# A change to a kernel

A Trainium2 kernel in raw Bass. Each change is traced through the code before it is run; then its result is given, and at the end why.

## The inputs

From the reference program:

~~~python
D_MODEL = 1024
BATCH = 1
SEQ = 256
DEPTH = 1
HEAD_DIM = 64
SWA_Q_HEADS = 8
SWA_KV_HEADS = 2
SWA_GROUP = SWA_Q_HEADS // SWA_KV_HEADS
WINDOW = 128
FOX_HEADS = 4
MLA_HEADS = 4
MLA_Q_RANK = 256
MLA_KV_RANK = 128
MLA_NOPE_DIM = 64
MLA_ROPE_DIM = 32
MLA_V_DIM = 64
ROPE_THETA = 10000.0
REL_BUCKETS = 32
REL_MAX_DIST = 128
D_FF = 2816
CONV_WIDTH = 3
Q_BLOCK = 128
EPS = 1e-6
NEG_INF = -1e30
SWA_WIDTH = SWA_Q_HEADS * HEAD_DIM
FOX_WIDTH = FOX_HEADS * HEAD_DIM
MLA_WIDTH = MLA_HEADS * MLA_V_DIM
MIX_WIDTH = SWA_WIDTH + FOX_WIDTH + MLA_WIDTH
SWA_COLS = (SWA_Q_HEADS + 2 * SWA_KV_HEADS) * HEAD_DIM
FOX_COLS = 3 * FOX_HEADS * HEAD_DIM + FOX_HEADS
MLA_COLS = MLA_Q_RANK + MLA_KV_RANK + MLA_ROPE_DIM
IN_COLS = SWA_COLS + FOX_COLS + MLA_COLS
MLA_QK_DIM = MLA_NOPE_DIM + MLA_ROPE_DIM
DEPTH_2 = 2
N_SB_HEADS = 8
N_MOBA_HEADS = 8
N_ATT_HEADS = N_SB_HEADS + N_MOBA_HEADS
ATT_W = N_ATT_HEADS * HEAD_DIM
SB_QBLOCK = 128
MOBA_BLOCK = 256
MOBA_TOPK = 3
NEG = -1e30
def setup_inputs(seed=0):
    out = dict(first_inputs(seed))
    for name, value in second_inputs(seed + 1).items():
        if name != "x":
            out[name + "_2"] = value
    return out
def setup_inputs(seed=0):
    import zlib
    import numpy as np
    out = dict(_drawn_inputs(seed))
    spreads = {}
    factors = {'swa_sinks': 3.27, 'conv_b': 2.961, 'ret_gn_2': 4.108}
    for name, (base, spread) in spreads.items():
        noise = np.random.default_rng([zlib.crc32(name.encode()), seed]).standard_normal(out[name].shape)
        drawn = base * np.exp(spread * noise) if base else spread * noise
        out[name] = __import__('jax').numpy.asarray(drawn.astype(out[name].dtype))
    for name, factor in factors.items():
        out[name] = (out[name] * factor).astype(out[name].dtype)
    return out
~~~

## The kernel

This version passes the check below. Parts that the changes do not touch are left out, as marked.

~~~python
import math
from contextlib import ExitStack
import concourse.bass as bass
import numpy as np
from concourse import mybir
F32 = mybir.dt.float32
F32R = mybir.dt.float32r
ACT = mybir.ActivationFunctionType
ALU = mybir.AluOpType
P = 128
S = 256
D = 1024
DT = D // P
# ... lines 14 to 18 left out
NEG = -1e30
HD = 64
# ... lines 21 to 28 left out
PHASES = [
    ("w_in", 9, DT, 2, 1), ("mla", 1, 1, 10, 1), ("w_out", 4, DT, 2, 1),
    ("up", 22, DT, 2, 1), ("down", 16, HALF, 1, 2),
    ("qkv", 12, DT, 2, 1), ("att_o", 4, DT, 2, 1), ("gu0", 22, DT, 2, 1), ("dn0", 16, HALF, 1, 2),
    ("ret_in", 24, DT, 2, 1), ("ret_o", 8, 2 * DT, 1, 1), ("gu1", 22, DT, 2, 1), ("dn1", 16, HALF, 1, 2),
]
MLA_UNITS = 4
ROW_CHUNKS = {"w_in": (7, 8), "qkv": range(8, 12), "ret_in": range(8, 16)}
class Phase:
    def __init__(self, name, n, kt, nb, per_unit, chunk0, unit0):
        self.name, self.n, self.kt, self.nb, self.per_unit = name, n, kt, nb, per_unit
        self.chunk0, self.unit0 = chunk0, unit0
        self.units = MLA_UNITS if name == "mla" else n // per_unit
    def size(self, c):
        if self.name == "w_in" and c == self.n - 1:
            return DT * P
        return self.kt * self.nb * P
    def row(self, c):
        return c in ROW_CHUNKS.get(self.name, ())
    def halves(self, c):
        n = self.size(c)
        if self.name == "mla":
            at = 2 * 3 * P
        else:
            at = n // 2 if n // P % 2 == 0 else (n // P + 1) // 2 * P
        return (0, at), (at, n)
def lay_out_phases():
    out, chunk, unit = {}, 0, 0
    for name, n, kt, nb, per in PHASES:
        ph = out[name] = Phase(name, n, kt, nb, per, chunk, unit)
# ... lines 59 to 61 left out
ORDER = list(PH.values())
CHUNKS = sum(ph.n for ph in ORDER)
def phase_of(chunk):
    for ph in ORDER:
# ... lines 66 to 68 left out
ADA_STEPS = [("w_in", 9, lambda c: int(c < 8) * (c % 2)), ("att1", 16, lambda c: int(c % 4 == 3)), ("down", 16, lambda c: c % 2),
# ... lines 70 to 72 left out
def ada_before(name, c):
    n = 0
    for at, steps_, f in ADA_STEPS:
        if at == name:
            return n + sum(f(i) for i in range(c))
        n += sum(f(i) for i in range(steps_))
# ... lines 79 to 81 left out
for _name, _n in [("pre", 8), ("qlat", 2), ("kvlat", 1), ("group", 8), ("post", 8), ("ffnpre", 8), ("conv_w", 132),
                  ("conv_b", 44), ("ffnpost", 8), ("norms2", 32), ("ada_b", 96), ("gn", 16), ("final", 8),
                  ("sinks", 8), ("fbias", 1), ("rel", 8)]:
    COLS[_name] = (sum(v[1] for v in COLS.values()), _n)
NCOLS = sum(v[1] for v in COLS.values())
# ... lines 87 to 89 left out
ARENA = 17152
# ... lines 91 to 97 left out
TAB1_AT = sum(n for _, n in ATT1[:ATT1.index(TAB1[0])])
TAB2_AT = sum(n for _, n in ATT2[:ATT2.index(TAB2[0])])
TAB3_AT = sum(n for _, n in RET[:RET.index(TAB3[0])])
class Step:
    def __init__(self, j, i=None):
        self.j, self.i = j, i
    def n(self, f):
        if self.i is None:
            return f(self.j)
        by = f(self.j + UNROLL) - f(self.j)
# ... lines 108 to 121 left out
NORM_GROUPS = [[8], [2, 1], [4, 2, 2], [8], [8], [8], [8], [8], [8], [8], [8]]
PRE, LATENT, GROUP, POST, FFNPRE, FFNPOST, L0, L0F, L1, L1F, FINAL = range(11)
SPLITS = [PRE, LATENT, GROUP, FFNPRE, L0, L0F, L1, L1F]
RESIDUALS = [POST, FFNPOST, FINAL]
def norm_tiles(norm):
    return sum(NORM_GROUPS[norm])
def scaled_before(norm):
    return sum(norm_tiles(i) for i in range(norm))
def tiles_before(norm):
    return sum(norm_tiles(i) for i in SPLITS if i < norm)
def x_before(norm):
    return sum(norm_tiles(i) for i in RESIDUALS if i < norm)
# ... lines 134 to 140 stand in the diff
        if k < at + n:
            return g
        at += n
HEADS1, HEADS2 = 16, 8
SB_HEADS, STICK = 8, 4
def build(nc, dram):
    ctx = ExitStack()
    with ctx:
        def sb(name, n, dt=F32, parts=P):
            return ctx.enter_context(nc.sbuf_tensor(name, [parts, n], dt))
        def sem(name):
            return ctx.enter_context(nc.semaphore(name))
# ... lines 153 to 155 left out
        h_hi, h_lo = sb("h_hi", DT * S, F32R), sb("h_lo", DT * S, F32R)
        hid_hi, hid_lo = sb("hid_hi", FT * S, F32R), sb("hid_lo", FT * S, F32R)
        x = sb("x", DT * S)
# ... lines 159 to 168 left out
        arena = sb("arena", ARENA)
        cond_silu = arena[:, ADA0 - D:ADA0]
        ada_raw = [arena[:, ADA0 + i * CHUNK:ADA0 + (i + 1) * CHUNK] for i in range(2)]
        def parts(table, end=ADA0 - D):
            at, out = 0, {}
            for name, n in table:
                out[name] = arena[:, at:at + n]
                at += n
            assert at <= end, (at, end)
# ... lines 178 to 181 left out
        band, onehot = arena[0:8, 4096:4096 + BAND], arena[0:BUCKETS + 1, 4096 + BAND:4096 + 2 * BAND]
        S_AT = sum(n for _, n in ATT1[:ATT1.index(("s", 1152))])
        lat_sq, lat_y = arena[:, S_AT:S_AT + 768], arena[:, S_AT + 768:S_AT + 1536]
        GATE_AT = sum(n for _, n in ATT1[:ATT1.index(("kn", 512))])
        gate_tmp = arena[0:4, GATE_AT:GATE_AT + 5 * S]
        a1["mixed"] = arena[:, 0:DT * S]
        def col(name, j, n=1, rows=P):
            o = COLS[name][0]
            return cols[0:rows, o + j:o + j + n]
        psum = [ctx.enter_context(nc.psum_tensor(f"psum{i}", [P, 512], F32)) for i in range(8)]
        lin, sco, tra, att = psum[0:2], psum[2:4], psum[4:6], psum[6:8]
        ssum, rbc = sco[0][:, 0:6], (sco[1][:, 0:S], sco[1][:, S:2 * S], tra[0][:, 0:S])
        x_in, cols_in, tab1_in, tab2_in, tab3_in = (sem(n) for n in ("x_in", "cols_in", "tab1_in", "tab2_in", "tab3_in"))
        onehot_in, ident_in, band_out, bias_in, y_out = sem("onehot_in"), sem("ident_in"), sem("band_out"), sem("bias_in"), sem("y_out")
        raw_in = [sem(f"raw_in{i}") for i in range(RAW_SLOTS)]
        hi_ready, split_ready, half_done = sem("hi_ready"), sem("split_ready"), sem("half_done")
        lin_free = [sem(f"lin_free{i}") for i in range(2)]
        mla_units = sem("mla_units")
        ada_in = [sem(f"ada_in{i}") for i in range(2)]
        ada_sum, ada_out, cond_in, cond_ready = (sem(n) for n in ("ada_sum", "ada_out", "cond_in", "cond_ready"))
        ones_filled, band_ps, band_ready = sem("ones_filled"), sem("band_ps"), sem("band_ready")
        sq_ready, ssum_ready, ms_ready, root_ready = sem("sq_ready"), sem("ssum_ready"), sem("ms_ready"), sem("root_ready")
        diag_ready, rbc_ready, t_ready = sem("diag_ready"), sem("rbc_ready"), sem("t_ready")
        hh_ready, h_tiles, x_tiles = sem("hh_ready"), sem("h_tiles"), sem("x_tiles")
        sq_added, busy_ready = sem("sq_added"), sem("busy_ready")
        dve_chain, act_chain = sem("dve_chain"), sem("act_chain")
        rot_ready, rot_done, f_in, f_ln, f_ready = (sem(n) for n in (
            "rot_ready", "rot_done", "f_in", "f_ln", "f_ready"))
        scores, scores_read, exps, probs, trans, trans_out, pv, att_out, o_hi, o_tiles = (sem(n) for n in (
            "scores", "scores_read", "exps", "probs", "trans", "trans_out", "pv", "att_out", "o_hi", "o_tiles"))
        z_ready, z_masked, z_ln, lm_ready, z_sum, z_sticks, stick = (sem(n) for n in (
            "z_ready", "z_masked", "z_ln", "lm_ready", "z_sum", "z_sticks", "stick"))
        conv_in, conv_tap, gelu_ready, hid_ready, hid_hh, hid_tiles = (sem(n) for n in (
            "conv_in", "conv_tap", "gelu_ready", "hid_ready", "hid_hh", "hid_tiles"))
        ret_rot, ret_s, ret_inner, v_centred, ret_o, ret_sq, ret_ssum, ret_ms, ret_root, ret_diag, ret_rbc = (
            sem(n) for n in ("ret_rot", "ret_s", "ret_inner", "v_centred", "ret_o", "ret_sq", "ret_ssum", "ret_ms",
                             "ret_root", "ret_diag", "ret_rbc"))
        ret_t, ret_y, ret_hh, ret_tiles = (sem(n) for n in ("ret_t", "ret_y", "ret_hh", "ret_tiles"))
# ... lines 220 to 231 left out
        def over(ap, n):
            return ap.unsqueeze(1).to_broadcast([ap.shape[0], n, ap.shape[1]])
# ... lines 234 to 237 left out
        NORM = {
            PRE: (x[:, :], e0["sq"], e0["y"], lambda k: col("pre", k), no_shift, hh, hl),
            LATENT: (a1["lat"], lat_sq, lat_y, lambda k: col("qlat", k) if k < 2 else col("kvlat", 0), no_shift, hid_hi, hid_lo),
            GROUP: (a1["mixed"], a1["bias"], arena[:, 4096:6144], lambda k: col("group", k), no_shift, hh, hl),
# ... lines 242 to 246 left out
        for i, layer, which in ((L0, 0, 0), (L0F, 0, 3), (L1, 1, 0), (L1F, 1, 3)):
# ... lines 248 to 253 left out
        for n in range(8):
# ... lines 255 to 257 left out
            heads1.append(dict(parts=[(half(a1["qa"], pair, h), half(a1["ka"], 0, h))], bias=(bias[:, P:S], bias),
                               sink=col("sinks", n), v=lambda kt, v=v, h=h: v[:, kt, HD * h:HD * h + HD], decay=None))
        mask = a1["mask"]
        for n in range(4):
            v = v3(a1["v_f"], 2)
            heads1.append(dict(parts=[(half(a1["qf"], n // 2, n % 2), half(a1["kf"], n // 2, n % 2))],
                               bias=(mask[:, 0:P], mask[:, P:384]), sink=None, decay=n,
                               v=lambda kt, v=v, n=n: v[:, kt, HD * n:HD * n + HD]))
        for n in range(4):
            v = v3(a1["v_m"], 2)
            rope = slice(ROPE * n, ROPE * n + ROPE)
            heads1.append(dict(parts=[(half(a1["qn"], n // 2, n % 2), half(a1["kn"], n // 2, n % 2)),
                                      (a1["qr"][rope, :], a1["kr"][rope, :])],
                               bias=(mask[:, 0:P], mask[:, P:384]), sink=None, decay=None,
                               v=lambda kt, v=v, n=n: v[:, kt, HD * n:HD * n + HD]))
        heads2 = []
        mask2, v2 = a2["mask"], v3(a2["v"], 2)
        for n in range(8, 16):
            heads2.append(dict(parts=[(half(a2["q"], n // 2, n % 2), half(a2["k"], n // 2, n % 2))],
                               bias=(mask2[:, 0:P], mask2[:, P:384]), sink=None, decay=None,
                               v=lambda kt, n=n: v2[:, kt, HD * n:HD * n + HD]))
# ... lines 279 to 288 left out
        def ret_head(first):
            return lambda c: (c - first) // 2 if c >= first and (c - first) % 2 == 0 and c < first + 2 * RET_H else None
# ... lines 291 to 293 left out
        at_rstd, at_spread = ret_head(14), ret_head(14)
        AT_T = {15: 0, 17: 1, 20: 2, 22: 3}
        AT_Y = {19: 0, 21: 1, 23: 2, 24: 3}
        def ret_bank(h):
            return (tra, att)[h % 2]
        ret_rbc_of = lambda h: sco[1][:, h % 2 * S:h % 2 * S + S]
# ... lines 300 to 311 stand in the diff
                    sp.wait_ge(ada_out, step.n(lambda c: f(c) - 1))
                sp.dma_start(ada_raw[slot], dram["ada"][bass.ds(step.n(lambda c: f(c) * P), P), :]).then_inc(ada_in[slot], 16)
            def weights_of(ph):
                def load(step):
                    chunk = ph.chunk0 + step.j
                    slot, n = chunk % RAW_SLOTS, ph.size(step.j)
                    if chunk >= RAW_SLOTS:
                        sp.wait_ge(split_ready, step.n(lambda c: 2 * (ph.chunk0 + c - RAW_SLOTS + 1)))
                    src = dram[ph.name][bass.ds(step.n(lambda c: c * P), P), 0:n]
                    sp.dma_start(raw[slot][:, 0:n], src).then_inc(raw_in[slot], 16)
                return load
            def phase(ph):
# ... lines 324 to 329 stand in the diff
            for ph in ORDER:
                if ph.name == "up":
                    sp.wait_ge(h_tiles, tiles_before(FFNPRE))
                    sp.dma_start(arena[:, TAB2_AT:TAB2_AT + dram["tab2"].shape[1]], dram["tab2"]).then_inc(tab2_in, 16)
                if ph.name == "gu0":
                    sp.wait_ge(o_tiles, 8)
                    sp.dma_start(arena[:, TAB3_AT:TAB3_AT + dram["tab3"].shape[1]], dram["tab3"]).then_inc(tab3_in, 16)
# ... lines 337 to 351 left out
            for k in (0, DT // 2):
                sp.wait_ge(x_tiles, x_before(FINAL) + k + DT // 2)
                cut = slice(k * S, (k + DT // 2) * S)
                sp.dma_start(dram["out"][:, cut], e0["y"][:, cut]).then_inc(y_out, 16)
            sp.wait_ge(y_out, 32)
        @block.gpsimd
        def _(pool):
            added = [0]
            def add_squares(i):
# ... lines 361 to 367 stand in the diff
                        nc.gpsimd.tensor_tensor(acc, acc, sq[:, k * S:(k + 1) * S], ALU.add).then_inc(sq_added, 1)
                        added[0] += 1
                    k0 += n
            add_squares(PRE)
            pool.wait_ge(band_ready, 1)
            pool.dma_start(dram["band"], band).then_inc(band_out, 16)
            pool.wait_ge(band_out, 16)
            pool.dma_start(dram["band_rows"], dram["band_repeat"]).then_inc(band_out, 16)
            pool.wait_ge(band_out, 32)
            pool.dma_start(v3(a1["bias"], 8), dram["band_skew"]).then_inc(bias_in, 16)
            for i in range(len(NORM_GROUPS)):
                if i != PRE:
                    add_squares(i)
        @block.scalar
        def _(act):
            chain = [0]
            def link(ins):
                chain[0] += 1
                ins.then_inc(act_chain, 1)
                act.wait_ge(act_chain, chain[0])
            def hi(chunk, step=None, ph=None):
                if chunk >= CHUNKS:
                    return
                of, c = phase_of(chunk)
                at = (lambda f: f(chunk)) if step is None else (lambda f: step.n(lambda c: f(ph.chunk0 + c + 1)))
                act.wait_ge(raw_in[chunk % RAW_SLOTS], at(lambda k: 16 * (k // RAW_SLOTS + 1)))
                for half, (a, b) in enumerate(of.halves(c)):
                    if chunk >= SPLIT_SLOTS:
                        before, cb = phase_of(chunk - SPLIT_SLOTS)
                        used = 1 if b <= before.halves(cb)[0][1] else 2
                        act.wait_ge(half_done, at(lambda k: 2 * (k - SPLIT_SLOTS) + used))
                    nc.scalar.activation(w_hi[chunk % SPLIT_SLOTS][:, a:b], raw[chunk % RAW_SLOTS][:, a:b], ACT.Copy)\
                        .then_inc(hi_ready, 1)
            def unit_ready(ph, step, f):
                act.wait_ge(half_done, step.n(lambda c: 2 * (ph.chunk0 + f(c) + 1)))
            def square(i, k=0, n=1, src=None):
                to, at = NORM[i][1], slice(k * S, (k + n) * S)
                nc.scalar.activation(to[:, at], NORM[i][0][:, at] if src is None else src, ACT.Square).then_inc(sq_ready, n)
            def root(i):
                n = 2 * len(NORM_GROUPS[i])
# ... lines 408 to 410 left out
            def round_h(i):
                _, _, tmp, _, shift, dst, _ = NORM[i]
                for k in range(norm_tiles(i)):
                    cut = slice(k * S, (k + 1) * S)
                    act.wait_ge(t_ready, scaled_before(i) + k + 1)
                    if shift(k) is None:
                        ins = nc.scalar.activation(dst[:, cut], tmp[:, cut], ACT.Copy)
                    else:
                        ins = nc.scalar.activation(dst[:, cut], tmp[:, cut], ACT.Identity, bias=shift(k))
                    ins.then_inc(hh_ready, 1)
            def square_residual(i, residual):
                for k in range(DT):
                    act.wait_ge(x_tiles, x_before(residual) + k + 1)
# ... lines 424 to 437 stand in the diff
            ph = PH["w_in"]
            dst = {0: [(a1["lat"][:, 0:512], 0, 512, 1.0)],
                   1: [(a1["lat"][:, 512:768], 0, 256, 1.0), (a1["kr"], 256, 512, 1.0)],
                   2: [(a1["qa"][:, 0:512], 0, 512, HD ** -0.5)], 3: [(a1["qa"][:, 512:1024], 0, 512, HD ** -0.5)],
                   4: [(a1["qf"], 0, 512, HD ** -0.5)], 5: [(a1["kf"], 0, 512, 1.0)],
                   6: [(a1["ka"], 0, 256, 1.0)], 7: [(a1["v_f"], 0, 512, 1.0)]}
            def leave_w_in(c):
                act.wait_ge(half_done, 2 * (c + 1))
                bank = lin[c % 2]
                if c == 0:
                    act.wait_ge(h_tiles, 8)
                if c == 6:
                    nc.scalar.activation(gate_tmp[:, 0:S], bank[0:4, S:2 * S], ACT.Identity, bias=col("fbias", 0, 1, 4))\
                        .then_inc(f_in, 1)
                if c == 8:
                    ins = nc.scalar.activation(v3(a1["v_a"], 2), v3(bank[:, :], 2)[:, :, 0:P], ACT.Copy)
                else:
                    for to, a, b, scale in dst[c]:
                        ins = nc.scalar.activation(to, bank[:, a:b], ACT.Copy, scale=scale)
                leave(ins, c)
            for c in range(ph.n):
                hi(ph.chunk0 + c + 1)
                if c:
                    leave_w_in(c - 1)
                if c == 3:
                    act.wait_ge(lin_free[0], 1)
                    act.wait_ge(lin_free[1], 1)
                    square(LATENT, 0, 3)
# ... lines 466 to 477 left out
            hi(PH["w_out"].chunk0)
# ... lines 479 to 481 left out
            for u, todo in enumerate([[(a1["qn"], 0, 512, qscale)],
# ... lines 483 to 489 left out
                else:
                    act.wait_ge(half_done, 2 * (PH["mla"].chunk0 + 1))
                for to, a, b, scale in todo:
                    ins = nc.scalar.activation(to, lin[(u0 + u) % 2][:, a:b], ACT.Copy, scale=scale)
                leave(ins, u0 + u)
            def exp_head(n, base, a, sink):
# ... lines 496 to 498 left out
                if sink is not None:
# ... lines 500 to 508 left out
            for n in range(HEADS1):
# ... lines 510 to 512 left out
                if n in (11, 13, 15):
                    k, many = {11: (0, 4), 13: (4, 1), 15: (5, 1)}[n]
                    act.wait_ge(att_out, k + many)
                    square(GROUP, k, many)
            copy_head(HEADS1 - 1, 0, a1)
            for k in (6, 7):
                act.wait_ge(att_out, k + 1)
                square(GROUP, k)
            root(GROUP)
            round_h(GROUP)
            def copy_units(ph, norm):
                per = ph.per_unit
                def leave_unit(step):
                    u = (step.j + 1) // per - 1
                    act.wait_ge(half_done, step.n(lambda c: 2 * (ph.chunk0 + c + 1)))
                    w = 512 // per
                    cut = bass.ds(step.n(lambda c: ((c + 1) // per - 1) * w), w)
                    bank = lin[(ph.unit0 + u) % 2][:, 0:w]
                    nc.scalar.activation(NORM[norm][1][:, cut], bank, ACT.Square).then_inc(sq_ready, w // S)
                    leave(nc.scalar.activation(e0["y"][:, cut], bank, ACT.Copy), ph.unit0 + u)
# ... lines 533 to 535 left out
            for c in range(ph.n):
                hi(ph.chunk0 + c + 1)
# ... lines 538 to 548 left out
            def conv_start(step):
                j = step.j - 1
                act.wait_ge(half_done, step.n(lambda c: 2 * (ph.chunk0 + c)))
# ... lines 552 to 566 left out
            def round_hid(step, lag, unit0=None):
                j = step.j - lag
                if unit0 is None:
# ... lines 570 to 574 left out
            def up_step(step):
                c = step.j
                if c < ph.n:
                    hi(ph.chunk0 + c + 1, step if step.i is not None else None, ph)
# ... lines 579 to 589 left out
            def down_step(step):
                hi(ph.chunk0 + step.j + 1, step if step.i is not None else None, ph)
# ... lines 592 to 600 left out
            def qkv_unit(c):
                act.wait_ge(half_done, 2 * (ph.chunk0 + c + 1))
                bank = lin[(ph.unit0 + c) % 2]
                if c == 0:
                    act.wait_ge(h_tiles, tiles_before(L0F))
                if c < 8:
                    to = a2["q" if c < 4 else "k"][:, c % 4 * 512:c % 4 * 512 + 512]
                    ins = nc.scalar.activation(to, bank[:, :], ACT.Copy, scale=HD ** -0.5 if c < 4 else 1.0)
                else:
                    to = v2[:, :, (c - 8) * S:(c - 7) * S]
                    ins = nc.scalar.activation(to, v3(bank[:, :], 2), ACT.Copy)
                leave(ins, ph.unit0 + c)
            for c in range(ph.n):
                hi(ph.chunk0 + c + 1)
# ... lines 615 to 620 left out
            def square_unit(ph, norm, unit, step=Step(0)):
                at = (lambda f: f(unit)) if step.i is None else (lambda f: step.n(lambda c: f(c // 2 - 2)))
                act.wait_ge(lin_free[(ph.unit0 + unit) % 2], at(lambda u: (ph.unit0 + u) // 2 + 1))
                w = DT // ph.units * S
                cut = bass.ds(at(lambda u: u * w), w)
                nc.scalar.activation(NORM[norm][1][:, cut], x[:, cut], ACT.Square).then_inc(sq_ready, w // S)
# ... lines 627 to 661 left out
            for c in range(ph.n):
                hi(ph.chunk0 + c + 1)
# ... lines 664 to 667 left out
            def swiglu(ph):
                def silu(step):
                    j = step.j - 1
                    act.wait_ge(half_done, step.n(lambda c: 2 * (ph.chunk0 + c)))
                    nc.scalar.activation(ff["g"][:, S * (j % 2):S * (j % 2) + S], lin[(ph.unit0 + j) % 2][:, 0:S], ACT.Silu)\
                        .then_inc(gelu_ready, 1)
                def step_(step):
                    hi(ph.chunk0 + step.j + 1, step if step.i is not None else None, ph)
# ... lines 676 to 681 left out
            def down(ph, norm):
                def one(step):
                    hi(ph.chunk0 + step.j + 1, step if step.i is not None else None, ph)
                    if step.j >= 4 and step.j % 2 == 0:
                        square_unit(ph, norm, step.j // 2 - 2, step)
                steps(act, ph.n, 4, 1, one)
                square_unit(ph, norm, DT - 2)
                square_unit(ph, norm, DT - 1)
# ... lines 690 to 696 left out
            def ret_unit(c):
                bank = lin[(ph.unit0 + c) % 2]
                act.wait_ge(half_done, 2 * (ph.chunk0 + c + 1))
                if c < 16:
                    j = c - 8
                    for r in range(2):
                        ins = nc.scalar.activation(v3(rt["v"], 2)[:, r, j * S:(j + 1) * S], bank[:, r * S:(r + 1) * S], ACT.Copy,
                                                   accum_out=v_sums[:, 4 * (j // 2) + 2 * r + j % 2:4 * (j // 2) + 2 * r + j % 2 + 1])
                else:
# ... lines 706 to 708 left out
                    ins = nc.scalar.activation(rt["g"][:, j % 4 * 512:(j % 4 + 1) * 512], bank[:, :], ACT.Silu)
# ... lines 710 to 722 left out
            for c in range(ph.n + 1):
                if c < ph.n:
                    hi(ph.chunk0 + c + 1)
                if c > 8:
                    ret_unit(c - 1)
                if at_squares(c) is not None:
                    ret_squares(at_squares(c))
                if at_rstd(c) is not None:
# ... lines 731 to 737 left out
            for c in range(ph.n):
                hi(ph.chunk0 + c + 1)
# ... lines 740 to 749 left out
        def _(pe):
            def three(out, w, hc, lc, start, stop):
                nc.tensor.matmul(out, w[0], hc, start=start, stop=False, skip_group_check=True)
                nc.tensor.matmul(out, w[0], lc, start=False, stop=False, skip_group_check=True)
                return nc.tensor.matmul(out, w[1], hc, start=False, stop=stop, skip_group_check=True)
# ... lines 755 to 758 left out
            def second_half(ph, step):
                pe.wait_ge(split_ready, step.n(lambda c: 2 * (ph.chunk0 + c) + 2))
            def by_feature(ph, step, first_tiles=None, rhs=None, k0=lambda c: 0):
                j = step.j
                f = lambda c: (c + ph.per_unit) // ph.per_unit - 1
                whi, wlo = weights(ph.chunk0 + j, step, ph)
                if j % ph.per_unit == 0:
                    unit_free(pe, ph, step, f)
                bank = lin[(ph.unit0 + f(j)) % 2]
# ... lines 768 to 787 stand in the diff
                unit_free(pe, ph, step, lambda c: c)
                bank = lin[(ph.unit0 + j) % 2]
                width = nb * P
                for r in range(2):
                    for k in range(ph.kt):
                        if r == 0 and k == ph.kt // 2:
                            second_half(ph, step)
                        w = slice(k * width, (k + 1) * width)
                        t = slice(k * S + r * P, k * S + r * P + P)
                        out = bank[:, r * S:r * S + width]
                        nc.tensor.matmul(out, h_hi[:, t], whi[:, w], start=k == 0, stop=False, skip_group_check=True)
                        nc.tensor.matmul(out, h_hi[:, t], wlo[:, w], start=False, stop=False, skip_group_check=True)
                        ins = nc.tensor.matmul(out, h_lo[:, t], whi[:, w], start=False, stop=k == ph.kt - 1,
                                               skip_group_check=True)
                        if r == 1 and k in (ph.kt // 2 - 1, ph.kt - 1):
                            ins.then_inc(half_done, 1)
            def keep_busy(n):
                for _ in range(n):
                    nc.tensor.matmul(tra[1][:, 0:S], busy[:, 0:P], busy[:, :], start=True, stop=True)
            def sums(i, wait=0):
# ... lines 808 to 818 stand in the diff
                                                   start=k == 0 and r == 0, stop=k == norm_tiles(i) - 1 and r == 1,
                                                   skip_group_check=True)
                    k0 += n
                ins.then_inc(ssum_ready, 1)
            def spread(i):
                for g in range(len(NORM_GROUPS[i])):
                    for r in range(2):
                        pe.wait_ge(diag_ready, 2 * (groups_before(i) + g) + r + 1)
# ... lines 827 to 846 stand in the diff
                    by_feature(ph, Step(c), (h_tiles, 0) if c == 0 else None)
                else:
                    by_row(ph, Step(c), 2 if c == 7 else 1)
                if c == 3:
                    sums(LATENT)
# ... lines 852 to 857 stand in the diff
            whi, wlo = weights(ph.chunk0, Step(0), ph)
            pe.wait_ge(h_tiles, tiles_before(GROUP))
            up, wide = 2 * 384, 384
            def latent(unit, at, out_cols, w0, tiles, width):
                for n, k in enumerate(tiles):
                    w = slice(w0 + n * width, w0 + n * width + P)
                    t = slice(k * S, (k + 1) * S)
                    ins = three(lin[(ph.unit0 + unit) % 2][:, at * S:(at + 1) * S], (whi[:, w], wlo[:, w]),
                                hid_hi[:, t], hid_lo[:, t], n == 0, n == len(tiles) - 1)
                return ins
            def latent_v(unit, at, r):
                t = slice(2 * S + r * P, 2 * S + r * P + P)
                w = slice(up + 2 * P, up + 4 * P)
                out = lin[(ph.unit0 + unit) % 2][:, at * S:(at + 1) * S]
                nc.tensor.matmul(out, hid_hi[:, t], whi[:, w], start=True, stop=False, skip_group_check=True)
                nc.tensor.matmul(out, hid_hi[:, t], wlo[:, w], start=False, stop=False, skip_group_check=True)
                return nc.tensor.matmul(out, hid_lo[:, t], whi[:, w], start=False, stop=True, skip_group_check=True)
            for u in range(MLA_UNITS):
# ... lines 876 to 879 left out
                elif u == 1:
                    latent(u, 0, None, 2 * P, (0, 1), wide).then_inc(half_done, 1)
                    second_half(ph, Step(0))
# ... lines 883 to 888 left out
                ins.then_inc(mla_units if u < MLA_UNITS - 1 else half_done, 1)
            units_done(pe, ph.unit0 + 2)
            rotate(1, a1["perm"], a1["qr"]).then_inc(rot_ready, 1)
            def score_head(n, base, head):
# ... lines 893 to 895 left out
                first, todo = True, []
                for q, k in head["parts"]:
                    todo.append((out[:, 0:P], q[:, 0:P], k[:, 0:P]))
                    todo.append((out[:, P:384], q[:, P:S], k))
                if head["decay"] is not None:
                    pick = ident[0:4, head["decay"]:head["decay"] + 1]
                    f, fneg = a1["f"][0:4, :], a1["fneg"][0:4, :]
                    for o, q, k in ((out[:, 0:P], slice(0, P), slice(0, P)), (out[:, P:384], slice(P, S), slice(0, S))):
                        n_k = k.stop - k.start
                        todo.append((o, f[:, q], pick.to_broadcast([4, n_k])))
                        todo.append((o, pick.to_broadcast([4, P]), fneg[:, k]))
                for m, (o, q, k) in enumerate(todo):
                    ins = nc.tensor.matmul(o, q, k, start=first, stop=m == len(todo) - 1, skip_group_check=True)
                    first = False
# ... lines 910 to 945 left out
            norm(GROUP)
            ph = PH["w_out"]
            for c in range(ph.n):
                by_feature(ph, Step(c), (h_tiles, tiles_before(GROUP)) if c == 0 else None)
            norm(POST)
            norm(FFNPRE, 50)
            def up_phase(name, i):
                ph = PH[name]
                by_feature(ph, Step(0), (h_tiles, tiles_before(i)))
                steps(pe, ph.n, 1, 1, lambda s: by_feature(ph, s) if s.i is not None or s.j else None)
            def down_phase(name, base):
                ph = PH[name]
                def one(step):
                    if step.i is None and step.j < 2:
                        pe.wait_ge(hid_tiles, base + HALF * (step.j + 1))
                    by_feature(ph, step, rhs=(hid_hi, hid_lo), k0=lambda c: HALF * (c % 2))
# ... lines 962 to 964 left out
            norm(FFNPOST)
            norm(L0, 50)
            ph = PH["qkv"]
            pe.wait_ge(tab2_in, 16)
# ... lines 969 to 997 left out
            def stick_values(n):
                pe.wait_ge(stick, n + 1)
                values(n, two(a2["pT"], n), lambda kt, n=n: v2[:, kt, HD * n:HD * n + HD], PAIRS1 + n // 2)
# ... lines 1001 to 1017 left out
            norm(L0F)
            up_phase("gu0", L0F)
            down_phase("dn0", FT)
            norm(L1)
            ph = PH["ret_in"]
            rv = v3(rt["v"], 2)
            def ret_scores(h):
# ... lines 1025 to 1028 left out
                for kt, (a, b) in enumerate(((0, S), (S, 384))):
                    for d in range(2):
                        t = (2 * h + d) * S
                        ins = nc.tensor.matmul(out[:, a:b], rt["k"][:, t + kt * P:t + kt * P + P], rt["q"][:, t + kt * P:t + S],
                                               start=kt == 0 and d == 0, stop=kt == 1 and d == 1, skip_group_check=True)
                ins.then_inc(ret_s, 1)
            def ret_values(h):
# ... lines 1036 to 1040 left out
                for f in range(4):
                    o = ret_bank(h)[f // 2][:, f % 2 * S:f % 2 * S + S]
                    v = slice(h * RET_DV + f * P, h * RET_DV + f * P + P)
# ... lines 1044 to 1063 left out
            for c in range(ph.n):
# ... lines 1065 to 1070 left out
                if at_spread(c) is not None:
                    ret_spread(at_spread(c))
                if at_values(c) is not None:
                    ret_values(at_values(c))
                if at_sums(c) is not None:
# ... lines 1076 to 1079 left out
            norm(L1F)
            up_phase("gu1", L1F)
            down_phase("dn1", 2 * FT)
            norm(FINAL)
        @block.vector
        def _(dve):
            chain = [0]
            def link(ins):
                chain[0] += 1
                ins.then_inc(dve_chain, 1)
                dve.wait_ge(dve_chain, chain[0])
            tt, stt, ts = nc.vector.tensor_tensor, nc.vector.scalar_tensor_tensor, nc.vector.tensor_scalar
            def lo(chunk, step=None, ph=None):
# ... lines 1093 to 1095 left out
                at = (lambda f: f(chunk)) if step is None else (lambda f: step.n(lambda c: f(ph.chunk0 + c + 1)))
                s = chunk % SPLIT_SLOTS
                for half, (a, b) in enumerate(of.halves(c)):
                    dve.wait_ge(hi_ready, at(lambda k: 2 * k + half + 1))
                    tt(w_lo[s][:, a:b], raw[chunk % RAW_SLOTS][:, a:b], w_hi[s][:, a:b].bitcast(F32), ALU.subtract)\
                        .then_inc(split_ready, 1)
            def rstd(i):
                sizes = NORM_GROUPS[i]
                n = 2 * len(sizes)
                dve.wait_ge(ssum_ready, i + 1)
                for g, nt in enumerate(sizes):
# ... lines 1107 to 1120 left out
            def scale_tile(i, k):
                src, _, tmp, gain_ = NORM[i][:4]
                cut = slice(k * S, (k + 1) * S)
                return stt(tmp[:, cut], src[:, cut], gain_(k), rbc[group_of(i, k)], ALU.mult, ALU.mult)
# ... lines 1125 to 1132 left out
            def norm_h(i):
                _, _, tmp, _, shift, hi_, lo_ = NORM[i]
                def rest_of(k):
                    cut = slice(k * S, (k + 1) * S)
                    dve.wait_ge(hh_ready, tiles_before(i) + k + 1)
                    if shift(k) is None:
                        ins = tt(lo_[:, cut], tmp[:, cut], hi_[:, cut].bitcast(F32), ALU.subtract)
                    else:
                        ins = stt(lo_[:, cut], tmp[:, cut], shift(k), hi_[:, cut].bitcast(F32), ALU.add, ALU.subtract)
# ... lines 1142 to 1144 left out
            def norm_residual(i):
                def add(k):
                    cut = slice(k * S, (k + 1) * S)
                    dve.wait_ge(t_ready, scaled_before(i) + k + 1)
                    tt(x[:, cut], x[:, cut], e0["y"][:, cut], ALU.add).then_inc(x_tiles, 1)
                rstd(i)
                scale_tiles(i, add)
            def piece(step, f):
# ... lines 1153 to 1155 left out
                for b in range(2):
                    w = ada_raw[slot][:, b * D:(b + 1) * D]
                    ins = nc.vector.tensor_tensor_reduce(w, w, cond_silu, 1.0, 0.0, ALU.mult, ALU.add, sums[:, b:b + 1])
                ins.then_inc(ada_sum, 1)
                dve.wait_ge(ada_sum, step.n(lambda c: f(c) + 1))
                tt(mod[:, bass.ds(step.n(lambda c: 2 * f(c)), 2)], sums, cols[:, bass.ds(step.n(lambda c: o + 2 * f(c)), 2)],
                   ALU.add).then_inc(ada_out, 1)
            def pieces(name, step):
                for m in range(ada_here(name, step.j)):
                    piece(step, lambda c, m=m: ada_before(name, c) + m)
            nc.vector.memset(ones[:, :], 1.0).then_inc(ones_filled, 1)
# ... lines 1167 to 1176 stand in the diff
                dve.wait_ge(rot_ready, n + 1)
                rot = tra[ROT_BANK[n]][:, 0:nt * S]
                link(tt(v3(tile, nt), v3(tile, nt), over(cos, nt), ALU.mult))
                tmp = ROT_TMP[n]
                link(tt(v3(tmp, nt), v3(rot, nt), over(sin, nt), ALU.mult))
                tt(tile, tile, tmp, ALU.add).then_inc(rot_done, 1)
            ROT_BANK = [0, 1, 0, 1, 0, 1]
            ROT_TMP = [a1["pT"][:, 2 * S:3 * S]] * 2 + [a2["rot"]] * 4
            for c in range(ph.n):
                lo(ph.chunk0 + c + 1)
                if c == 4:
                    rstd(LATENT)
                if c == 5:
                    _, _, lat_t, _, _, lat_hi, lat_lo = NORM[LATENT]
                    def lat_rest(k):
                        cut = slice(k * S, (k + 1) * S)
                        dve.wait_ge(hh_ready, tiles_before(LATENT) + k + 1)
# ... lines 1194 to 1199 stand in the diff
            link(stt(gate_tmp[:, 4 * S:5 * S], gate_tmp[:, 0:S], 0.0, gate_tmp[:, 3 * S:4 * S], ALU.min, ALU.subtract))
            link(nc.vector.tensor_tensor_scan(a1["f"][0:4, :], ones[0:4, :], gate_tmp[:, 4 * S:5 * S], 0.0, ALU.mult, ALU.add))
            ts(a1["fneg"][0:4, :], a1["f"][0:4, :], -1.0, None, ALU.mult).then_inc(f_ready, 1)
            lo(PH["w_out"].chunk0)
            rotary(1, a1["qr"], a1["cos"], a1["sin"], 1)
            def score_head(n, base, head, a):
# ... lines 1206 to 1210 left out
                first = NEG * 3 if head["sink"] is None else head["sink"]
                nc.vector.tensor_tensor_reduce(s[:, 0:P], out[:, 0:P], head["bias"][0], 1.0, first, ALU.add, ALU.max, hs[:, 0:1])
                link(nc.vector.tensor_tensor_reduce(s[:, P:384], out[:, P:384], head["bias"][1], 1.0, first, ALU.add, ALU.max,
                                                    hs[:, 1:2]))
                ts(hs[:, 2:4], hs[:, 0:2], -1.0, None, ALU.mult).then_inc(scores_read, 1)
            def weigh_head(n, base, head, a):
# ... lines 1217 to 1220 left out
                if head["sink"] is not None:
# ... lines 1222 to 1241 left out
            norm_h(GROUP)
# ... lines 1243 to 1251 left out
            def taps(step):
                j = step.j - 1
                bank = lin[(ph.unit0 + j) % 2]
                dve.wait_ge(conv_in, step.n(lambda c: c))
                for back in (1, 2):
                    for s in range(2):
# ... lines 1258 to 1261 left out
                        ins = stt(u[:, back:S], bank[:, S * s:S * s + S - back], w, u[:, back:S], ALU.mult, ALU.add)
# ... lines 1263 to 1269 left out
            def rest(step, lag, base):
                j = step.j - lag
                dve.wait_ge(hid_hh, step.n(lambda c: base + c - lag + 1))
                cut = bass.ds(step.n(lambda c: (c - lag) * S), S)
                tt(hid_lo[:, cut], ff["hid"][:, S * (j % 2):S * (j % 2) + S], hid_hi[:, cut].bitcast(F32), ALU.subtract)\
# ... lines 1275 to 1278 left out
            def up_step(step):
                c = step.j
                if c < ph.n:
                    lo(ph.chunk0 + c + 1, step if step.i is not None else None, ph)
# ... lines 1283 to 1292 left out
            def down_step(ph, step, out):
                lo(ph.chunk0 + step.j + 1, step if step.i is not None else None, ph)
                if out is not None and step.j >= 2 and step.j % 2 == 0:
# ... lines 1296 to 1300 left out
            def gain(i):
# ... lines 1302 to 1304 left out
                at = 48 * layer + 8 * which
                link(stt(gscale[:, 8 * n:8 * n + 8], mod[:, at:at + 8], 1.0, col("norms2", 8 * n, 8), ALU.add, ALU.mult))
            def residual_units(ph, layer, which):
                w = 2 // ph.per_unit if ph.nb == 2 else 1
                def out(step):
                    u = (step.j + 1) // ph.per_unit - 1
                    dve.wait_ge(half_done, step.n(lambda c: 2 * (ph.chunk0 + c + 1)))
                    for b in range(w):
                        k = lambda c, b=b: ((c + 1) // ph.per_unit - 1) * w + b
# ... lines 1314 to 1321 left out
            dve.wait_ge(tab2_in, 16)
# ... lines 1323 to 1363 left out
            def swiglu(ph, base):
                def one(step):
                    c = step.j
                    if c < ph.n:
                        lo(ph.chunk0 + c + 1, step if step.i is not None else None, ph)
                    if c >= 1:
                        bank = (ph.unit0 + c - 1) % 2
                        product(step, 1, base, lin[bank][:, S:2 * S]).then_inc(lin_free[bank], 1)
# ... lines 1372 to 1387 left out
            dve.wait_ge(tab3_in, 16)
            def ret_rotary(c):
                bank = v3(lin[(ph.unit0 + c) % 2][:, :], 2)
                to = v3(rt["q" if c < 4 else "k"][:, c % 4 * 512:c % 4 * 512 + 512], 2)
                rot = v3(rt["rot"], 2)
                dve.wait_ge(half_done, 2 * (ph.chunk0 + c + 1))
                link(tt(to, bank, over(rt["cos"], 2), ALU.mult))
# ... lines 1395 to 1432 left out
            def ret_gate(h):
# ... lines 1434 to 1436 left out
                for m in range(2):
                    units_done(dve, ph.unit0 + 16 + 2 * h + m + 1)
                    for f in (2 * m, 2 * m + 1):
                        cut = slice(f * S, (f + 1) * S)
# ... lines 1441 to 1478 left out
def tables():
    f32 = np.float32
    key, query = np.arange(P)[:, None], np.arange(P)[None, :]
# ... lines 1482 to 1528 left out
def lay_out(i):
# ... lines 1530 to 1534 left out
    def blocks(w):
# ... lines 1536 to 1546 left out
    arrays["cond"] = np.tile(i["c_2"][0], (P, 1))
    arrays["x"] = np.ascontiguousarray(i["x"][0].T.reshape(DT, P, S).transpose(1, 0, 2)).reshape(P, DT * S)
    order = np.concatenate([np.r_[j * HD:(j + 1) * HD, (4 + j) * HD:(5 + j) * HD] for j in range(4)])
# ... lines 1550 to 1552 left out
    w_in = np.concatenate([m[:, :384], np.tile(m[:, 384:416], (1, 4)), a[:, order], f[:, :512], a[:, 512:640],
# ... lines 1554 to 1596 left out
def program(nc, arrays):
    dram = {n: nc.dram_tensor(f"in_{n}", a.shape, F32, kind="ExternalInput").ap() for n, a in arrays.items()}
    dram["out"] = nc.dram_tensor("out_0", (P, DT * S), F32, kind="ExternalOutput").ap()
# ... lines 1600 to 1613 left out
~~~

## The check

Each version is built for the chip and then run in the instruction-level simulator with its race detector on. The run must end, and the outputs must be finite and agree with the reference within bounds. A version can fail by a data race, a semaphore race, a deadlock, NaN or inf, wrong values, a read of memory that it has not written, or a refusal by the build. The simulator fills memory that was never written with NaN and refuses most reads of bytes that still belong to an earlier tile.

## Change 1, to the kernel above

~~~diff
--- before.py
+++ after.py
@@ -134,7 +134,9 @@
 def groups_before(norm):
     return sum(len(NORM_GROUPS[i]) for i in range(norm))
 def gathered_before(norm):
-    return sum(max(n - 2, 0) for i in range(norm) for n in NORM_GROUPS[i])
+    return sum(additions(i, n) for i in range(norm) for n in NORM_GROUPS[i])
+def additions(norm, n):
+    return max(n - 1 - (1 if norm == GROUP else 3), 0)
 def group_of(norm, k):
     at = 0
     for g, n in enumerate(NORM_GROUPS[norm]):
@@ -300,12 +302,12 @@
         block = ctx.enter_context(nc.Block())
         @block.sync
         def _(sp):
-            sp.dma_start(x[:, :], dram["x"]).then_inc(x_in, 16)
+            for k in (0, DT // 2):
+                cut = slice(k * S, (k + DT // 2) * S)
+                sp.dma_start(x[:, cut], dram["x"][:, cut]).then_inc(x_in, 16)
             sp.dma_start(cols[:, :], dram["cols"]).then_inc(cols_in, 16)
             sp.dma_start(onehot, dram["onehot"]).then_inc(onehot_in, 16)
             sp.dma_start(ident[:, :], dram["ident"]).then_inc(ident_in, 16)
-            sp.dma_start(arena[:, TAB1_AT:TAB1_AT + dram["tab1"].shape[1]], dram["tab1"]).then_inc(tab1_in, 16)
-            sp.dma_start(cond_silu, dram["cond"]).then_inc(cond_in, 16)
             def load_ada(step, f):
                 slot = f(step.j) % 2
                 if f(step.j) >= 2:
@@ -324,6 +326,10 @@
                 load = weights_of(ph)
                 def one(step):
                     load(step)
+                    if ph.name == "w_in" and step.j == 0:
+                        sp.dma_start(cond_silu, dram["cond"]).then_inc(cond_in, 16)
+                    if ph.name == "w_in" and step.j == 2:
+                        sp.dma_start(arena[:, TAB1_AT:TAB1_AT + dram["tab1"].shape[1]], dram["tab1"]).then_inc(tab1_in, 16)
                     for m in range(ada_here(ph.name, step.j)):
                         load_ada(step, lambda c, m=m: ada_before(ph.name, c) + m)
                 steps(sp, ph.n, 4, 0, one)
@@ -361,7 +367,7 @@
                 sq, k0 = NORM[i][1], 0
                 for n in NORM_GROUPS[i]:
                     acc = sq[:, k0 * S:(k0 + 1) * S]
-                    for k in range(k0 + 1, k0 + n - 1):
+                    for k in range(k0 + 1, k0 + 1 + additions(i, n)):
                         pool.wait_ge(sq_ready, scaled_before(i) + k + 1)
                         if k > k0 + 1:
                             pool.wait_ge(sq_added, added[0])
@@ -424,14 +430,14 @@
                     square(i, k)
             act.wait_ge(ones_filled, 1)
             nc.scalar.activation(busy[:, :], ones[:, :], ACT.Copy).then_inc(busy_ready, 1)
+            for k in range(0, DT, 2):
+                if k % 4 == 0:
+                    act.wait_ge(x_in, 16 * (k // 4 + 1))
+                square(PRE, k, 2)
             act.wait_ge(band_ps, 1)
             nc.scalar.activation(band, tra[0][0:8, 0:BAND], ACT.Copy).then_inc(band_ready, 1)
-            act.wait_ge(x_in, 16)
-            for k in range(0, DT, 2):
-                square(PRE, k, 2)
-            act.wait_ge(ones_filled, 1)
+            hi(0)
             root(PRE)
-            hi(0)
             round_h(PRE)
             act.wait_ge(cond_in, 16)
             nc.scalar.activation(cond_silu, cond_silu, ACT.Silu).then_inc(cond_ready, 1)
@@ -768,20 +774,25 @@
                 r_hi, r_lo = rhs or (h_hi, h_lo)
                 blocks = ph.nb * ph.kt
                 cut2 = ph.halves(j)[1][0] // P
-                for b in range(ph.nb):
-                    for k in range(ph.kt):
-                        at = b * ph.kt + k
-                        if at == cut2:
-                            second_half(ph, step)
-                        if first_tiles is not None and b == 0:
-                            pe.wait_ge(first_tiles[0], first_tiles[1] + k + 1)
-                        cut = slice(at * P, at * P + P)
-                        t = slice((k0(j) + k) * S, (k0(j) + k + 1) * S)
-                        ins = three(bank[:, b * S:(b + 1) * S], (whi[:, cut], wlo[:, cut]), r_hi[:, t], r_lo[:, t],
-                                    start=(k == 0 and j % ph.per_unit == 0),
-                                    stop=(k == ph.kt - 1 and j % ph.per_unit == ph.per_unit - 1))
-                        if at in (cut2 - 1, blocks - 1):
-                            ins.then_inc(half_done, 1)
+                order = [(b, k) for b in range(ph.nb) for k in range(ph.kt)]
+                if first_tiles is not None:
+                    order.sort(key=lambda o: o[1])
+                half_at = 0
+                for n, (b, k) in enumerate(order):
+                    at = b * ph.kt + k
+                    if at >= cut2 and half_at == 0:
+                        half_at = 1
+                        second_half(ph, step)
+                    if first_tiles is not None and b == 0:
+                        pe.wait_ge(first_tiles[0], first_tiles[1] + k + 1)
+                    cut = slice(at * P, at * P + P)
+                    t = slice((k0(j) + k) * S, (k0(j) + k + 1) * S)
+                    first = n == 0 if first_tiles is not None else k == 0
+                    ins = three(bank[:, b * S:(b + 1) * S], (whi[:, cut], wlo[:, cut]), r_hi[:, t], r_lo[:, t],
+                                start=first and j % ph.per_unit == 0,
+                                stop=(k == ph.kt - 1 and j % ph.per_unit == ph.per_unit - 1))
+                    if at in (cut2 - 1, blocks - 1):
+                        ins.then_inc(half_done, 1)
             def by_row(ph, step, nb=2):
                 j = step.j
                 whi, wlo = weights(ph.chunk0 + j, step, ph)
@@ -808,11 +819,11 @@
                 sq, k0, added = NORM[i][1], 0, gathered_before(i)
                 keep_busy(wait)
                 for g, n in enumerate(NORM_GROUPS[i]):
-                    todo = [k0, k0 + n - 1] if n > 1 else [k0]
-                    added += max(n - 2, 0)
-                    for k in todo:
+                    gathered = additions(i, n)
+                    added += gathered
+                    for k in [k0] + list(range(k0 + 1 + gathered, k0 + n)):
                         pe.wait_ge(sq_ready, scaled_before(i) + k + 1)
-                        if n > 2 and k == k0:
+                        if gathered and k == k0:
                             pe.wait_ge(sq_added, added)
                         for r in range(2):
                             ins = nc.tensor.matmul(ssum[:, 2 * g + r:2 * g + r + 1], sq[:, k * S + r * P:k * S + r * P + P], ones[:, 0:1],
@@ -827,20 +838,20 @@
                         at = slice((2 * g + r) * P, (2 * g + r + 1) * P)
                         ins = nc.tensor.matmul(rbc[g][:, r * P:(r + 1) * P], ones[:, 0:P], diag[:, at], start=True, stop=True)
                 ins.then_inc(rbc_ready, 1)
-            def norm(i, wait=8):
+            def norm(i, wait=8, chain=16, tiles=8):
                 sums(i, wait)
-                keep_busy(16)
+                keep_busy(chain)
                 spread(i)
-                keep_busy(12)
+                keep_busy(tiles)
             def rotate(n, perm, src, width=S):
                 return nc.tensor.matmul(tra[n % 2][:, 0:width], perm, src, start=True, stop=True)
             pe.wait_ge(busy_ready, 1)
-            keep_busy(24)
+            keep_busy(16)
             pe.wait_ge(cols_in, 16)
             pe.wait_ge(onehot_in, 16)
             nc.tensor.matmul(tra[0][0:8, 0:BAND], col("rel", 0, 8, BUCKETS + 1), onehot, start=True, stop=True).then_inc(band_ps, 1)
             pe.wait_ge(ones_filled, 1)
-            norm(PRE)
+            norm(PRE, 0, 8, 4)
             ph = PH["w_in"]
             for c in range(ph.n):
                 if c < 7:
@@ -852,6 +863,7 @@
                 if c == 4:
                     spread(LATENT)
                     pe.wait_ge(band_ready, 1)
+                    pe.wait_ge(tab1_in, 16)
                     units_done(pe, 2)
                     rotate(0, a1["perm"], a1["kr"]).then_inc(rot_ready, 1)
             ph = PH["mla"]
@@ -1167,10 +1179,9 @@
             dve.wait_ge(cols_in, 16)
             dve.wait_ge(cols_in, 16)
             dve.wait_ge(ident_in, 16)
-            dve.wait_ge(x_in, 16)
+            dve.wait_ge(x_in, 32)
             norm_h(PRE)
             lo(0)
-            dve.wait_ge(tab1_in, 16)
             dve.wait_ge(cond_ready, 1)
             ph = PH["w_in"]
             def rotary(n, tile, cos, sin, nt):
@@ -1194,6 +1205,7 @@
                         tt(lat_lo[:, cut], lat_t[:, cut], lat_hi[:, cut].bitcast(F32), ALU.subtract).then_inc(h_tiles, 1)
                     scale_tiles(LATENT, lat_rest)
                 if c == 6:
+                    dve.wait_ge(tab1_in, 16)
                     rotary(0, a1["kr"], a1["cos"], a1["sin"], 1)
                 pieces(ph.name, Step(c))
             dve.wait_ge(f_ln, 1)
~~~

### Trace

1. The diff in order.
 - `gathered_before` now sums `additions(norm, n)`: 2 for GROUP's n=4, 4 for n=8, 0 for n≤2.
 - SP: `x` arrives in two DMAs, both on `x_in`. The `tab1` and `cond` loads move behind weight loads 2 and 0 of `w_in`.
 - Pool: the loop bound follows `additions` (semaphore `sq_added`).
 - Act: the squares of PRE move before the band copy, with waits on `x_in` of 16 and 32. `hi(0)` moves before `root(PRE)`.
 - PE `by_feature`: k-major order when `first_tiles` is given, a single `start`, and a new place for `second_half`.
 - PE `sums`: more ones-matmuls into `ssum`.
 - PE `norm`: `keep_busy` counts; a new `tab1_in` wait before `rotate(0)`.
 - DVE: `x_in` 32; the `tab1_in` wait moves to c == 6.

2. Additions. PRE, n=8: `n - 1 - 3` = 4, so Pool adds k = 1..4, waiting for `sq_ready` 2..5. PE takes 0 and then `range(5, 8)` = 5, 6, 7. All eight tiles count once. GROUP's first group, n=4: 2 additions, k = 1, 2, and PE takes 0 and 3. Its n=2 groups: 0 additions, PE takes both. LATENT [2,1]: 0 additions, PE takes 0,1 and then 2. PE waits `sq_added` at `added`, which starts from `gathered_before(i)`: 0 for PRE, so 4. Pool's `added[0]` also reaches 4 there. For GROUP both start at 4 and reach 6; for POST both go from 6 to 10. The chained wait inside Pool still applies for k > k0+1. The counts agree, and start and stop in `ssum` are still given once each, at the first and last matmul.

3. `by_feature`, chunk 0 of `w_in`: nb=2, kt=8, blocks=16, `halves` cut at 1024, cut2=8. The sorted order is (0,0), (1,0), (0,1), (1,1) and so on, so at = 0, 8, 1, 9, ..., 7, 15. Do the accumulation bits survive? Only n == 0 has start=True. The Trainium skill's PSUM page states that `first_mm` clears the whole bank's bits in the quadrants written, and that later matmuls without it overwrite where the bit is clear. (1,0) therefore overwrites columns 256..511 and then accumulates. Keeping start at k == 0 for b=1 would have cleared b=0's bits, and the new `first` avoids that. That closes.

4. Half counts. `second_half` waits for `2*chunk+2` at n=1, before the first block with at ≥ 8. `half_done` rises at at=7 (n=14) and at=15 (n=15). By n=14 all blocks 0..7 have been read, so releasing half one is sound. Could the early wait stall for ever? DVE's `lo(0)` follows `norm_h(PRE)`, which needs only PE's `spread(PRE)`, issued before chunk 0. Act's `hi(0)` precedes `root(PRE)` and needs only `raw_in` slot 0. No cycle appears. For `ret_o`, nb=1, the sort changes nothing.

5. The `tab1` move. SP issues it after load 2 of `w_in`. Among the readers printed, PE's `rotate(0, a1["perm"], ...)` at c == 4 now waits for `tab1_in` 16, and DVE's cos/sin in `rotary(0, ...)` at c == 6 follow a wait. Later DVE readers of mask follow in program order, and PE's later `perm` reads follow its own wait. The same arena columns were loaded at the start before, alongside every early buffer. `cond_silu` is guarded by `cond_in` 16 on act and `cond_ready` on DVE. Both close.

6. The band. PE writes `tra[0][0:8, ...]` and act reads it after four squares. Meanwhile PE's `keep_busy` writes `tra[1]`, `sums` writes `sco[0]`, and spread for PRE writes `rbc[0]` in `sco[1]`. None is `tra[0]`. `rotate(0)` waits for `band_ready` before writing `tra[0]`. The squares need only `x_in`, so delaying the band copy creates no cycle.

7. `x_in`. SP runs, back to back:
 `for k in (0, DT // 2): ... sp.dma_start(x[:, cut], dram["x"][:, cut]).then_inc(x_in, 16)`
 with k = 0 (columns 0..1023) and k = 4 (columns 1024..2047). No wait stands between them, so both are in flight on one semaphore. Act runs `act.wait_ge(x_in, 16 * (k // 4 + 1))`: k=0 gives 16, k=2 gives no wait, k=4 gives 32. Does 16 mean that the first half landed?

8. The Trainium skill's DMA page says a DMA's 16 increments come one per engine as each finishes, that completion is not FIFO per issuing engine, and that with two DMAs in flight on one semaphore a wait for the first count can be met partly by the second's increments. Each half is a 128-partition tile, so k=16 engines. Engine 0 may post both its +1s while engine 15 has posted none. For example, 8 engines finishing both halves give 16 while the other 8 still owe half one. `square(PRE, 0, 2)` then reads `x[:, 0:512]` on partitions not yet written.

9. Could another line order them? Act's prior wait is `ones_filled`, which is unrelated to DMA. SP has no wait between the two starts. DVE's `x_in` 32 is the full total and is sound, but it does not guard act's read. The nearby printed patterns differ: `y_out` is waited on only at 32, `band_out` is waited on between its DMAs, and `raw_in` and `ada_in` use one semaphore per slot. Nothing closes the question: the wait for 16 can be met by different increments.

10. Weighing. Steps 2 to 6 hold. The fault is the intermediate wait of 16 on a semaphore shared by two unordered DMAs, met at act's first square. On a timeline where half one lands first, the values would be right, so wrong values are not certain; the ambiguity of the wait exists on every schedule and is what the race detector would report. The forecast is a semaphore race, with an unordered read of `x` as its companion.

Verdict before the run: it fails with a semaphore race (chance of passing: 10 in 100).

### Result

The version failed with a semaphore race.

~~~text
SemaphoreRace: Activation (I-858) waits for semaphore $100 x_in >= 16, which can be met by SP (I-52) (incremented it to 16) and also by SP (I-53) (incremented it to 32): on hardware the wait may pass after either.
~~~

## Trying a fix

Steps 7 to 9 already found this fault: Activation's I-858 is the first `x_in` wait, for 16, and SP's I-52 and I-53 are the two half loads, raising the count to 16 and 32. A repair can give each half its own count. Separate semaphores do so and keep both loads in flight.

~~~diff
--- before.py
+++ after.py
@@ -200,4 +200,5 @@
         lin_free = [sem(f"lin_free{i}") for i in range(2)]
         mla_units = sem("mla_units")
+        x_rest = sem("x_rest")
         ada_in = [sem(f"ada_in{i}") for i in range(2)]
         ada_sum, ada_out, cond_in, cond_ready = (sem(n) for n in ("ada_sum", "ada_out", "cond_in", "cond_ready"))
@@ -305,5 +306,5 @@
             for k in (0, DT // 2):
                 cut = slice(k * S, (k + DT // 2) * S)
-                sp.dma_start(x[:, cut], dram["x"][:, cut]).then_inc(x_in, 16)
+                sp.dma_start(x[:, cut], dram["x"][:, cut]).then_inc(x_rest if k else x_in, 16)
             sp.dma_start(cols[:, :], dram["cols"]).then_inc(cols_in, 16)
             sp.dma_start(onehot, dram["onehot"]).then_inc(onehot_in, 16)
@@ -433,5 +434,5 @@
             for k in range(0, DT, 2):
                 if k % 4 == 0:
-                    act.wait_ge(x_in, 16 * (k // 4 + 1))
+                    act.wait_ge(x_rest if k else x_in, 16)
                 square(PRE, k, 2)
             act.wait_ge(band_ps, 1)
@@ -1180,5 +1181,6 @@
             dve.wait_ge(cols_in, 16)
             dve.wait_ge(ident_in, 16)
-            dve.wait_ge(x_in, 32)
+            dve.wait_ge(x_in, 16)
+            dve.wait_ge(x_rest, 16)
             norm_h(PRE)
             lo(0)
~~~

`x_in` and `x_rest` each receive one 16, so every wait for 16 names one whole half. Act waits for the matching half before its squares, and DVE waits for both. One more semaphore is needed, which likely fits. What remains is a hidden second fault: the squares no longer follow the band copy, and the layout of `e0` is not printed, nor is any further reader of `tab1`. Printed counts and matmul flags agree, so passing is likely. Chance of passing: 86 in 100.

The patched version passed the check.

The run confirms that separate counts remove the reported race. It tests no hunk alone, and the patched version was not run on a chip. The patch cures the fault and keeps both half loads in flight, at the price of one semaphore. The forecast's "nor is any further reader of `tab1`" is false: `rotate(1, a1["perm"], a1["qr"])` and `rotary(1, a1["qr"], a1["cos"], a1["sin"], 1)` are printed.

## Why change 1 failed

The deciding rule is in the Trainium skill's DMA page: with two DMAs in flight on one semaphore, a wait for the first count can be met partly by the second's increments, so it does not show that the first has landed. The kernel before the change had one `x` load, so 16 was its full total. A chip can be harmed: the skill page reports stale partitions on trn2 from such a shared semaphore. This kernel on a chip: not run.

The trace in hindsight. The forecast before the run was right, by the real cause; steps 7 and 8 decided it. Step 4 has a false statement: `norm_h(PRE)` "needs only PE's `spread(PRE)`". It also executes `dve.wait_ge(hh_ready, tiles_before(i) + k + 1)`, which Activation's `round_h(PRE)` feeds after `hi(0)` and `root(PRE)`. Its conclusion of no cycle stands, and the patched version, which keeps those lines, bears it out. Step 10's "Steps 2 to 6 hold" is too broad by that one statement. Step 4's remark on `ret_o` holds from the printed `PHASES` entry, whose nb is 1. What shares the arena columns of step 5 rests on left-out lines. The pass settles the doubts on `additions`, the sorted order and the moved `tab1` load for the check only. The trace named no separate second fault, and the run showed none.

To carry over. When one load is split into several DMAs on the same semaphore, check every wait below the full total: a partial count does not say which of them has landed, unless each later DMA is ordered after the earlier one's full count or after the reader's own wait.
